# A change to a kernel

A Trainium2 kernel in Tile. Each change is traced through the code before it is run; then its result is given, and at the end why.

## The inputs

From the reference program:

~~~python
D_MODEL = 1024
BATCH = 1
SEQ = 1024
DEPTH = 1
GRID_W = 64
CTX_LEN = 256
MLSTM_HEADS = 4
MLSTM_DH = 128
MLSTM_W = MLSTM_HEADS * MLSTM_DH
MLSTM_CHUNK = 64
QK_CONV = 3
N_GATES = 4 * MLSTM_HEADS
ATTN_HEADS = 8
KV_HEADS = 2
ATTN_DH = 64
ATTN_W = ATTN_HEADS * ATTN_DH
KV_W = KV_HEADS * ATTN_DH
GQA_GROUP = ATTN_HEADS // KV_HEADS
WINDOW = 128
ATTN_BLOCK = 128
ROPE_BASE = 10000.0
ROPE_AXIS_PAIRS = ATTN_DH // 4
MIX_W = MLSTM_W + ATTN_W
IN_SPLITS = (2 * MLSTM_W, 3 * MLSTM_W, 4 * MLSTM_W, 4 * MLSTM_W + N_GATES,
             4 * MLSTM_W + N_GATES + ATTN_W, 4 * MLSTM_W + N_GATES + ATTN_W + KV_W)
IN_COLS = 4 * MLSTM_W + N_GATES + ATTN_W + 2 * KV_W
D_FF = 2816
FFN_CONV = 3
EPS = 1e-6
kernel_name = 'hymba_mlstm_swa_convglu_dit'
_drawn_inputs = setup_inputs
def setup_inputs(seed: int = 0) -> dict:
    key = jax.random.key(seed)
    ks = jax.random.split(key, 20)
    nrm = lambda k, shape, s: jax.random.normal(k, shape, jnp.float32) * s
    f_bias = jnp.linspace(3.0, 6.0, MLSTM_HEADS, dtype=jnp.float32)
    zero_h = jnp.zeros((MLSTM_HEADS,), jnp.float32)
    gate_base = jnp.stack([zero_h, f_bias, zero_h, f_bias]).reshape(-1)
    return {
        'x': nrm(ks[0], (BATCH, SEQ, D_MODEL), 1.0),
        'c': nrm(ks[1], (BATCH, D_MODEL), 1.0),
        'ctx': nrm(ks[2], (BATCH, CTX_LEN, D_MODEL), 1.0),
        'c_ctx': nrm(ks[3], (D_MODEL,), 1.0),
        'w_ada': nrm(ks[4], (DEPTH, D_MODEL, 6 * D_MODEL), 0.5 * D_MODEL ** -0.5),
        'b_ada': nrm(ks[5], (DEPTH, 6 * D_MODEL), 0.02),
        'norm_mix': 1.0 + nrm(ks[6], (DEPTH, D_MODEL), 0.02),
        'norm_ffn': 1.0 + nrm(ks[7], (DEPTH, D_MODEL), 0.02),
        'w_in': nrm(ks[8], (DEPTH, D_MODEL, IN_COLS), D_MODEL ** -0.5),
        'gate_b': gate_base[None, :] + nrm(ks[9], (DEPTH, N_GATES), 0.1),
        'qk_conv_w': nrm(ks[10], (DEPTH, QK_CONV, 2 * MLSTM_W), QK_CONV ** -0.5),
        'qk_conv_b': nrm(ks[11], (DEPTH, 2 * MLSTM_W), 0.02),
        'mlstm_norm': 1.0 + nrm(ks[12], (DEPTH, MLSTM_W), 0.02),
        'attn_sink': nrm(ks[13], (DEPTH, ATTN_HEADS), 0.5),
        'w_out': nrm(ks[14], (DEPTH, MIX_W, D_MODEL), MIX_W ** -0.5),
        'w_up': nrm(ks[15], (DEPTH, D_MODEL, 2 * D_FF), D_MODEL ** -0.5),
        'ffn_conv_w': nrm(ks[16], (DEPTH, FFN_CONV, D_FF), FFN_CONV ** -0.5),
        'ffn_conv_b': nrm(ks[17], (DEPTH, D_FF), 0.02),
        'w_down': nrm(ks[18], (DEPTH, D_FF, D_MODEL), D_FF ** -0.5),
        'final_norm': 1.0 + nrm(ks[19], (D_MODEL,), 0.02),
    }
def setup_inputs(seed=0):
    import zlib
    import numpy as np
    out = dict(_drawn_inputs(seed))
    spreads = {}
    factors = {'ctx': 3.172,
     'norm_mix': 8.0,
     'norm_ffn': 8.0,
     'qk_conv_b': 173.944,
     'mlstm_norm': 32.398,
     'attn_sink': 8.0,
     'ffn_conv_b': 23.414,
     'final_norm': 22.655}
    for name, (base, spread) in spreads.items():
        noise = np.random.default_rng([zlib.crc32(name.encode()), seed]).standard_normal(out[name].shape)
        drawn = base * np.exp(spread * noise) if base else spread * noise
        out[name] = jnp.asarray(drawn.astype(out[name].dtype))
    for name, factor in factors.items():
        out[name] = (out[name] * factor).astype(out[name].dtype)
    return out
~~~

## The kernel

This version passes the check below. Parts that the changes do not touch are left out, as marked.

~~~python
from contextlib import ExitStack
import numpy as np
import concourse.bass as bass
import concourse.tile as tile
from concourse import mybir
F32 = mybir.dt.float32
F32R = mybir.dt.float32r
BF16 = mybir.dt.bfloat16
AF = mybir.ActivationFunctionType
ALU = mybir.AluOpType
AX = mybir.AxisListType
PSUM = bass.MemoryType.PSUM
DRAM = bass.MemoryType.DRAM
P = 128
D = 1024
KT = D // P
SEQ = 1024
CTX = 256
NL = SEQ // P
NC = CTX // P
NCH = NL + NC
H = 4
DH = 128
AH = 8
KVH = 2
ADH = 64
FF = 2816
NF = FF // P
EPS = 1e-6
BIG = 1e30
XW = 272
PB = 6
RATE = 1.4
RATE3 = 0.37
QB = 2
GC = (-1, 1, 3, 5)
NA = 1
LAG = 2
LW3 = 12
FN = 7
TN = 5
SA = 2
LW = 5
WBS = (4, 4, 5, 6)
HB = 4
XB = 4
CUT = 4
MV = ((1, 3), (3,), (1, 3))
SP = {}
# ... lines 50 to 52 left out
    SP[_n] = (_o, _o + _w)
    _o += _w
NSP = _o
RW = {}
# ... lines 57 to 60 left out
NRW = _o
def build(tc, I, out, dbg=None):
    nc = tc.nc
    dbg = dbg or {}
    V, S, G, T = nc.vector, nc.scalar, nc.gpsimd, nc.tensor
    top = ExitStack()
    cp = top.enter_context(tc.tile_pool(name="cp", bufs=1))
    ident = cp.tile([P, P], F32, name="ident")
    identr = cp.tile([P, P], F32R, name="identr")
    identb = cp.tile([P, P], BF16, name="identb")
    ones = cp.tile([P, P], F32, name="ones")
    amask = cp.tile([P, 2, P], BF16, name="amask")
    nsink = cp.tile([P, AH], F32, name="nsink")
    sp = cp.tile([P, NSP], F32, name="sp")
    ada2 = cp.tile([P, 32], F32, name="ada2")
    scc = cp.tile([P, KT], F32, name="scc")
    eps_t = cp.tile([P, 1], F32, name="eps_t")
    cp.tile([P, 24], F32, name="pad")
    def spc(n, i=0, w=1):
        a = SP[n][0] + i
        return sp[:, a:a + w]
    def rwc(n, i=0, w=None):
        a, b = RW[n]
        return rw[:, a + i:(b if w is None else a + i + w)]
    nc.sync.dma_start(sp[:], I["sp"])
    nc.sync.dma_start(ident[:], I["cst"][:, 0])
    def dump(name, ap):
        if name in dbg:
            nc.sync.dma_start(dbg[name], ap)
    kvp = top.enter_context(tc.tile_pool(name="kvp", bufs=1, space=DRAM))
    kv_d = kvp.tile([NCH, P, 2 * P], F32, name="kv_d")
    q_d = kvp.tile([NL, P, AH, P], F32, name="q_d")
    row_d = kvp.tile([32, P], F32, name="row_d")
    x2_d = [kvp.tile([P, D], F32, name=f"x2_d{b}") for b in range(NL)]
    act_d = [kvp.tile([P, SEQ], F32, name=f"act_d{m}") for m in range(NF)]
    rstk = ExitStack()
    rp = rstk.enter_context(tc.tile_pool(name="rp", bufs=1, side="right"))
    ym = rp.tile([P, NL, 512], F32, name="ym")
    p1 = ExitStack()
    hps = [p1.enter_context(tc.tile_pool(name=f"hp{n}", bufs=1)) for n in range(2)]
    hl_ = lambda n: [hps[n].tile([P, KT, 512], F32R, name=f"hl{n}{i}", tag=f"hl{n}{i}") for i in range(2)]
    hl = [hl_(0)]
    cstk = ExitStack()
    sr = cstk.enter_context(tc.tile_pool(name="sr", bufs=2, side="right"))
    hcp = cstk.enter_context(tc.tile_pool(name="hcp", bufs=1, side="right"))
    hc = [hcp.tile([P, KT, CTX], F32R, name=f"hc{i}") for i in range(2)]
    def hsl(part, kt, c):
        if c < NC:
            return hc[part][:, kt, c * P:(c + 1) * P]
        c -= NC
        return hl[c // 4][part][:, kt, c % 4 * P:(c % 4 + 1) * P]
    st = p1.enter_context(tc.tile_pool(name="st", bufs=2))
    def load_split(src, w, rawf=None):
        hi, lo = (st.tile([P, KT, XW], F32R, name=n, tag=n)[:].rearrange("p a b -> p (a b)")[:, :KT * w]
                  .rearrange("p (k f) -> p k f", k=KT) for n in ("wh", "wl"))
        for q in range(2):
            ks = slice(4 * q, 4 * q + 4)
            raw = rawf() if rawf else sr.tile([P, 4, XW], F32, name="wr", tag="wr")
            nc.sync.dma_start(raw[:, :, :w], src[:, ks, :])
            S.copy(hi[:, ks, :w], raw[:, :, :w])
            V.tensor_tensor(out=lo[:, ks, :w], in0=raw[:, :, :w], in1=hi[:, ks, :w].bitcast(F32), op=ALU.subtract)
        return hi, lo
    pdk, pkk, plk, pa_ = (ExitStack() for _ in range(4))
    pd = pdk.enter_context(tc.tile_pool(name="pd", bufs=2, space=PSUM, side="right"))
    pk = pkk.enter_context(tc.tile_pool(name="pk", bufs=1, space=PSUM))
    pl = plk.enter_context(tc.tile_pool(name="pl", bufs=4, space=PSUM))
    xp = p1.enter_context(tc.tile_pool(name="xp", bufs=2))
    gates = xp.tile([P, NCH, 16], F32, name="gates", bufs=1)
    tri = xp.tile([P, 2, P], F32, name="tri", bufs=1)
    bigr = xp.tile([P, 2, P], F32R, name="bigr", bufs=1)
    rw = xp.tile([P, 536], F32, name="rw", bufs=1)
    rope = xp.tile([P, 2, NL, ADH], F32, name="rope", bufs=1)
    p0 = ExitStack()
    xt = p0.enter_context(tc.tile_pool(name="xt", bufs=1))
    xin = p0.enter_context(tc.tile_pool(name="xin", bufs=XB))
    xT = xt.tile([P, KT, NCH * P], F32, name="xT")
    ssum = xt.tile([P, NCH], F32, name="ssum")
    rstd = xt.tile([P, NCH], F32, name="rstd")
    sc = xt.tile([P, 2 * KT], F32, name="sc")
    arow = ym[:, 1]
    scp = ym[:, 2, 0:32 * KT].rearrange("p (k j) -> p k j", k=KT)
    sel = xt.tile([P, 2], F32, name="sel")
    modG = xt.tile([P, KT, 2], F32, name="modG")
    modS = xt.tile([P, KT, 2], F32, name="modS")
# ... lines 145 to 153 left out
    def x_load(c):
        xis[c] = xin.tile([P, D], F32, name="xi", tag="xi")
        src = I["ctx"][c * P:(c + 1) * P, :] if c < NC else I["x"][(c - NC) * P:(c - NC + 1) * P, :]
        nc.sync.dma_start(xis[c][:], src)
    def x_norm(c):
        xi = xis[c]
        S.activation(ym[:, 0].bitcast(BF16), xi[:], AF.Square, accum_out=ssum[:, c:c + 1])
        S.activation(rstd[:, c:c + 1], ssum[:, c:c + 1], AF.Sqrt, bias=eps_t[:], scale=1.0 / D)
        V.reciprocal(rstd[:, c:c + 1], rstd[:, c:c + 1])
        V.tensor_scalar(out=xi[:], in0=xi[:], scalar1=rstd[:, c:c + 1], scalar2=None, op0=ALU.mult)
    def x_trans(c):
        xi = xis.pop(c)
        for q in range(2):
            pts[c, q] = pl.tile([P, 4, P], F32, name="pt", tag="l")
            for k in range(4):
                kt = 4 * q + k
                T.transpose(pts[c, q][:, k, :], xi[:, kt * P:(kt + 1) * P], ident[:])
    def x_evac(c):
        for q, e in enumerate((S.copy, V.tensor_copy)):
            e(xT[:, 4 * q:4 * q + 4, c * P:(c + 1) * P], pts.pop((c, q))[:])
    def bc(ap, n):
        return ap.unsqueeze(2).broadcast_to([ap.shape[0], ap.shape[1], n])
    pas = {}
    def ada_piece(n, q, cut=1):
        if q == 0:
            pas[n] = pd.tile([P, 512], F32, name="pa", tag="d")
        pa = pas[n]
        if n == 1:
            wt = st.tile([P, KT, XW], F32R, name="wt", tag=("wh", "wl")[q])
            wa = wt[:].rearrange("p a b -> p (a b)")[:, 0:2048].bitcast(F32).rearrange("p (k f) -> p k f", k=4)
        else:
            if q == 0:
                was[n] = hps[1].tile([P, KT, 512], F32, name="wa", tag=("hl10", "hl11")[n == 2])
            wa = was[n][:, 4 * q:4 * q + 4]
        w = 4 // cut
        for i in range(cut):
            r0 = 512 * q + P * w * i
            nc.sync.dma_start(
                wa[:, w * i:w * i + w], I["w_ada"][r0:r0 + P * w, 512 * n:512 * n + 512].rearrange("(k p) f -> p k f", p=P))
        for k in range(4):
            T.matmul(pa[32 * k:32 * k + 32], scp[:, 4 * q + k], wa[:, k, :], start=q == 0, stop=q == 1)
        if q == 1:
            S.copy(arow, pa[:])
    was = {}
    def ada_vec(n):
        pm = pl.tile([P, 512], F32, name="pm", tag="l")
        for j in range(4):
            T.matmul(pm[:, 2 * j:2 * j + 2], arow[:, j * P:(j + 1) * P], sel[:], start=True, stop=True)
        half, dst = n % 2, (modS, modG)[n // 2]
        k4 = slice(4 * half, 4 * half + 4)
        V.tensor_tensor(out=dst[:, k4], in0=pm[:, 0:8].rearrange("p (j c) -> p j c", j=4),
                        in1=bc(spc(("bsh_a", "bsc_a")[n // 2], 4 * half, 4), 2), op=ALU.add)
        if n >= 2:
            V.scalar_tensor_tensor(out=dst[:, k4], in0=dst[:, k4], scalar=1.0, in1=bc(spc("nmix", 4 * half, 4), 2),
                                   op0=ALU.add, op1=ALU.mult)
    def modulate(half, grp):
        t0, w, j, dst = ((0, 256, 1, hc), (256, 512, 0, hl[0]), (768, 512, 0, hl[-1]))[grp]
        hhs = {}
        kts = [kt for kt in range(4 * half, 4 * half + 4)]
        kts.sort(key=lambda kt: kt % 4 not in MV[grp])
        for kt in kts:
            hhs[kt] = xin.tile([P, 512], F32, name="hh", tag="hh", bufs=HB)[:, :w]
            eng = V if kt % 4 in MV[grp] else G
            eng.tensor_scalar(out=hhs[kt], in0=xT[:, kt, t0:t0 + w], scalar1=modG[:, kt, j:j + 1],
                              scalar2=modS[:, kt, j:j + 1], op0=ALU.mult, op1=ALU.add)
        for kt in kts:
            S.copy(dst[0][:, kt, 0:w], hhs[kt])
            V.tensor_tensor(out=dst[1][:, kt, 0:w], in0=hhs[kt],
                            in1=dst[0][:, kt, 0:w].bitcast(F32), op=ALU.subtract)
    def mm3(ps, st_hi, st_lo, mv_hi, mv_lo, first, last):
        T.matmul(ps, st_hi, mv_hi, start=first, stop=False)
        T.matmul(ps, st_hi, mv_lo, start=False, stop=False)
        T.matmul(ps, st_lo, mv_hi, start=False, stop=last)
    pxs = {}
    def px_mm(c, kts):
        if kts[0] == 0:
            pxs[c] = pd.tile([P, 512], F32, name="px", tag="d")
        px = pxs[c]
        for kt in kts:
            mm3(px[:, :XW], hsl(0, kt, c), hsl(1, kt, c), wX[0][:, kt, :], wX[1][:, kt, :], kt == 0, kt == KT - 1)
    def px_out(c):
        px = pxs.pop(c)
        V.tensor_tensor(out=gates[:, c, :], in0=px[:, 0:16], in1=rwc("gate_b"), op=ALU.add)
        kv = xp.tile([P, 2 * P], F32, name="kv", tag="kv", bufs=3)
        if c < NC:
            S.copy(kv[:], px[:, 16:XW])
        else:
            S.copy(kv[:, P:], px[:, 16 + P:XW])
            kr = xp.tile([P, P], F32, name="kr", tag="kr")
            S.copy(kr[:], px[:, 16:16 + P])
            ta = xp.tile([P, 2, P], F32, name="ta", tag="ta", bufs=1)
            for i in range(2):
                G.tensor_tensor(out=ta[:, i].rearrange("p (h e) -> p h e", h=KVH),
                                in0=kr[:].rearrange("p (h e) -> p h e", h=KVH),
                                in1=rope[:, i, c - NC].unsqueeze(1).broadcast_to([P, KVH, ADH]), op=ALU.mult)
            tv = ta[:].rearrange("p i (a s j) -> p i a s j", s=2, j=16)
            kvv = kv[:, :P].rearrange("p (a s j) -> p a s j", s=2, j=16)
            G.tensor_tensor(out=kvv[:, :, 0], in0=tv[:, 0, :, 0], in1=tv[:, 1, :, 1], op=ALU.subtract)
            G.tensor_tensor(out=kvv[:, :, 1], in0=tv[:, 1, :, 0], in1=tv[:, 0, :, 1], op=ALU.add)
        nc.sync.dma_start(kv_d[c], kv[:])
    K0, K1 = range(4), range(4, 8)
    with tc.manual_schedule(engines={mybir.EngineType.PE, mybir.EngineType.DVE, mybir.EngineType.Activation, mybir.EngineType.Pool}):
        ada_piece(0, 0, cut=CUT)
        x_load(0); x_norm(0)
        ada_piece(0, 1)
        x_load(1); x_trans(0); x_norm(1); x_evac(0)
        ada_piece(2, 0)
        ada_vec(0)
        x_load(2); x_trans(1); x_norm(2); x_evac(1)
        ada_piece(2, 1)
        x_load(3); x_trans(2); x_norm(3); x_evac(2)
        ada_piece(1, 0)
        ada_vec(2)
        modulate(0, 0)
        x_load(4); x_trans(3); x_norm(4); x_evac(3)
        wX = load_split(I["w_x"], XW)
        ada_piece(1, 1)
        x_load(5); x_trans(4); x_norm(5); x_evac(4)
        ada_piece(3, 0)
        ada_vec(1)
        x_trans(5); x_evac(5)
        modulate(0, 1)
        ada_piece(3, 1)
        ada_vec(3)
        x_load(6); x_norm(6)
        nc.sync.dma_start(rw[:], I["rw"][0:1, 0:536].broadcast_to([P, 536]))
        px_mm(0, K0)
        px_mm(1, K0)
        modulate(1, 0)
        x_trans(6); x_evac(6)
        x_load(7); x_norm(7)
        hl.append(hl_(1))
        px_mm(0, K1); px_out(0)
        modulate(1, 1)
        px_mm(1, K1); px_out(1)
        x_trans(7); x_evac(7)
        nc.sync.dma_start(tri[:], I["cst"][:, 1:3])
        x_load(8); x_norm(8)
        nc.sync.dma_start(rope[:], I["rope"])
        px_mm(2, range(8)); px_out(2)
        x_trans(8); x_evac(8)
        x_load(9); x_norm(9)
        px_mm(3, range(8)); px_out(3)
        x_trans(9); x_evac(9)
        modulate(0, 2)
        wkq = load_split(I["w_h"][0, 0], 256)
        px_mm(4, range(8)); px_out(4)
        modulate(1, 2)
        px_mm(5, range(8)); px_out(5)
        bigf = xin.tile([P, D], F32, name="bigf", tag="xi")[:].rearrange("p (a b c) -> p a b c", a=4, b=2)
        nc.sync.dma_start(bigf[:, 0], I["cst"][:, 3:5])
# ... lines 305 to 311 left out
        for c in range(6, NCH):
            px_mm(c, range(8)); px_out(c)
    p0.close()
    mstk = ExitStack()
    gp = mstk.enter_context(tc.tile_pool(name="gp", bufs=1))
    qk = mstk.enter_context(tc.tile_pool(name="qk", bufs=2))
    tp = mstk.enter_context(tc.tile_pool(name="tp", bufs=2))
    astk = ExitStack()
    ap2 = astk.enter_context(tc.tile_pool(name="ap2", bufs=2))
    def g80(name, dt=F32):
        return gp.tile([P, 2, NCH, H], dt, name=name)
# ... lines 323 to 326 left out
    rr = gp.tile([40, 2, P], F32, name="rr")
    cm = gp.tile([40, 2, P], F32, name="cm")
    dg = gp.tile([40, 2, 40], F32, name="dg")
# ... lines 330 to 332 left out
    M_ = lf
# ... lines 334 to 336 left out
    def gate_chain():
# ... lines 338 to 353 left out
        pg = pl.tile([P, 512], F32, name="pg", tag="l")
# ... lines 355 to 361 left out
        pr = pl.tile([P, 512], F32, name="pr", tag="l")
# ... lines 363 to 370 left out
        pc = pl.tile([P, 512], F32, name="pc", tag="l")
# ... lines 372 to 396 left out
    def conv(dst, ps, w, cb):
        S.activation(dst, ps[:, :w], AF.Identity, bias=spc("qkc", cb + 3), scale=spc("qkc", cb + 1))
        V.scalar_tensor_tensor(out=dst[:, 1:w], in0=ps[:, 0:w - 1], scalar=spc("qkc", cb), in1=dst[:, 1:w],
                               op0=ALU.mult, op1=ALU.add)
        V.scalar_tensor_tensor(out=dst[:, 0:w - 1], in0=ps[:, 1:w], scalar=spc("qkc", cb + 2), in1=dst[:, 0:w - 1],
                               op0=ALU.mult, op1=ALU.add)
    def silu(dst, ps, w):
        S.activation(ps[:, :w], dst, AF.Tanh)
        V.scalar_tensor_tensor(out=dst, in0=ps[:, :w], scalar=1.0, in1=dst, op0=ALU.add, op1=ALU.mult)
    marks = []
    def heads():
        return (qk.tile([P, NCH * P], F32, name="kT", tag="kT"), qk.tile([P, SEQ], F32, name="qT", tag="qT"),
                qk.tile([P, NCH, DH + 1], F32, name="va", tag="va"))
    def dense(h, wkq, wvo, kT, qT, va):
        def kq(which):
            pp = pk.tile([P, SEQ], F32, name="pp", tag="pp")
            pc_ = pd.tile([P, 512], F32, name="pc_", tag="d") if which == 0 else None
# ... lines 414 to 435 left out
        def vo(b):
            pv = pd.tile([P, 512], F32, name="pv", tag="d")
            for kt in range(KT):
                mm3(pv[:, :256], hsl(0, kt, NC + b), hsl(1, kt, NC + b), wvo[0][0][:, kt, :256], wvo[0][1][:, kt, :256],
                    kt == 0, kt == KT - 1)
                if kt % 2:
                    yield 0.64
            S.copy(va[:, NC + b, 0:DH], pv[:, 0:DH])
            marks.append(V.tensor_copy(ym[:, b, h * DH:(h + 1) * DH], pv[:, DH:2 * DH]).ins)
            while later:
                silu(*later.pop())
# ... lines 447 to 450 left out
        pc_ = pd.tile([P, 512], F32, name="pc_", tag="d")
# ... lines 452 to 456 left out
        vct = xp.tile([P, CTX], F32, name="vct", tag="kv", bufs=3)
# ... lines 458 to 461 left out
        pt = pl.tile([P, 512], F32, name="pt", tag="l")
# ... lines 463 to 474 left out
    def mlstm(h, kT, qT, va):
        cbk = tp.tile([P, NL, DH + 1], F32, name="cbk", tag="cbk", bufs=1)
        kwf = tp.tile([P, NCH - 1, DH], F32, name="kwf", tag="kwf", bufs=1)
        hid = tp.tile([P, NL, DH], F32, name="hid", tag="hid", bufs=1)
        hss = tp.tile([P, NL], F32, name="hss", tag="hss")
# ... lines 480 to 483 left out
        def tr(c):
            pn = pl.tile([P, 512], F32, name="pn", tag="l")
            T.transpose(pn[:, 0:P], kT[:, c * P:(c + 1) * P], ident[:])
            kwb = None
            if c != NC:
                kwb = tp.tile([P, DH], F32, name="kwb", tag="kwb", bufs=3)
                kins[0] = S.activation(kwb[:], pn[:, 0:P], AF.Copy, scale=g1(gw, 1, c)).ins
            if c < NCH - 1:
                V.tensor_scalar(out=kwf[:, c], in0=pn[:, 0:P], scalar1=g1(gw, 0, c), scalar2=None, op0=ALU.mult)
            return pn, kwb
# ... lines 494 to 498 left out
        for i, c in enumerate(order[1][:-1]):
# ... lines 500 to 505 left out
            if c == 1:
                nx = tp.tile([P, E1], F32, name="cst", tag="cst")[:]
# ... lines 508 to 528 left out
        def step(c, ps):
            T.matmul(ps, kwf[:, c], va[:, c], start=True, stop=True)
            nx = tp.tile([P, E1], F32, name="cst", tag="cst")
            if cf[0] is None:
                V.tensor_copy(nx[:], ps)
            else:
                V.scalar_tensor_tensor(out=nx[:], in0=cf[0], scalar=g1(gd, 0, c), in1=ps, op0=ALU.mult, op1=ALU.add)
            cf[0] = nx[:]
        def first(c):
            b = c - NC
            dm = tp.tile([P, 4, P], F32R, name="dm", tag="dm")
# ... lines 540 to 542 left out
            pe = pl.tile([P, 512], F32, name="pe", tag="l")
# ... lines 544 to 548 left out
            ee = tp.tile([P, 2, P], F32, name="ee", tag="ee")
# ... lines 550 to 554 left out
        def second(c, ee):
            b = c - NC
            qs = qT[:, b * P:(b + 1) * P]
            pj = pl.tile([P, 512], F32, name="pj", tag="l")
            pi = pl.tile([P, 512], F32, name="pi", tag="l")
# ... lines 560 to 565 left out
            nm = tp.tile([P, 2, E1], F32, name="nm", tag="nm")
# ... lines 567 to 569 left out
            dn = tp.tile([P, 2], F32, name="dn", tag="dn")
# ... lines 571 to 577 left out
        for c in range(NC):
            pn = pl.tile([P, 512], F32, name="pn", tag="l")
# ... lines 580 to 589 left out
        def finish():
            S.activation(hss[:], hss[:], AF.Sqrt, bias=eps_t[:], scale=1.0 / DH)
            V.reciprocal(hss[:], hss[:])
            for b in range(NL):
                V.scalar_tensor_tensor(out=yv[:, b], in0=hid[:, b], scalar=hss[:, b:b + 1], in1=yv[:, b],
                                       op0=ALU.mult, op1=ALU.mult)
# ... lines 596 to 599 left out
    onesr = gp.tile([P, P], F32R, name="onesr")
    V.tensor_copy(onesr[:], ones[:])
    def ada_second(n):
        acc = ap2.tile([P, 512], F32, name="acc", tag="acc")
        for kt in range(KT):
            w2 = ap2.tile([P, 512], F32, name="w2", tag="w2")
# ... lines 606 to 612 left out
        pq = pl.tile([P, 512], F32, name="pq", tag="l")
# ... lines 614 to 617 left out
    def ada_next():
        if ada_todo:
            g = ada_second(ada_todo.pop(0))
            next(g)
            if ada_prev:
                next(ada_prev.pop())
            ada_prev.append(g)
        elif ada_prev:
            next(ada_prev.pop())
    def row(i):
        return row_d[8 * i:8 * i + 8, :].rearrange("(o a) b -> o (a b)", o=1).broadcast_to([P, D])
    def kprep(c):
        kb = xp.tile([P, KVH, 2, ADH], F32, name="kb", tag="kv", bufs=3)
        for i in range(2):
            nc.sync.dma_start(kb[:, :, i], kv_d[c][:, 0:P].rearrange("p (g e) -> p g e", g=KVH))
        yield
        pt = pO.tile([P, 512], F32, name="po", tag="o") if c % 2 else pU.tile([P, 2 * P], F32, name="u", tag="u")
        for g in range(KVH):
            T.transpose(pt[:, g * P:(g + 1) * P], kb[:, g].rearrange("p a e -> p (a e)"), ident[:])
        pv = pt[:, 0:256].rearrange("p (g s) -> p g s", g=KVH)
        hi, lo = (kT2[i][:, :, c * P:(c + 1) * P] for i in range(2))
        S.copy(hi, pv)
        V.tensor_tensor(out=lo, in0=pv, in1=hi.bitcast(F32), op=ALU.subtract)
    def qproj(i, b):
        px = pd.tile([P, 512], F32, name="px", tag="d")
# ... lines 643 to 647 left out
        if i == 0:
            zs.append(pq.tile([P, 2, 2 * P], F32, name="z", tag="p_", bufs=PB, padded_shape=[P, 2, 320]))
        qt = zs[b][:, i]
        S.activation(qt, px[:, :256], AF.Copy, scale=float(ADH) ** -0.5)
        ta = xp.tile([P, 2 * P], F32, name="ta3", tag="ta", bufs=1)
# ... lines 653 to 660 left out
    def qtrans(i, b):
        qs = pq.tile([P, 4, 2, ADH], F32R, name="qs", tag="qs", bufs=3)
        qh = zs[b][:, i].rearrange("p (h e) -> p h e", h=4)
        S.copy(qs[:, :, 0], qh)
        V.tensor_tensor(out=qs[:, :, 1], in0=qh, in1=qs[:, :, 0].bitcast(F32), op=ALU.subtract)
        yield
        pt = pl.tile([P, 512], F32, name="pt", tag="l")
        for j in range(4):
            T.transpose(pt[:, j * P:(j + 1) * P].bitcast(F32R), qs[:, j].rearrange("p a e -> p (a e)"), identr[:])
        QT = pq.tile([P, 4, P], F32R, name="QTo", tag="QTo", bufs=2)
        S.copy(QT[:], pt[:].rearrange("p (j q) -> p j q", j=4))
        nc.sync.dma_start(q_d[b][:, 4 * i:4 * i + 4, :], QT[:].bitcast(F32))
    def load_wo(kt, eng, pool, tag=None):
        raw = wm.tile([P, D], F32, name="wor", tag="wor", bufs=2)
        nc.sync.dma_start(raw[:], I["w_out"][kt * P:(kt + 1) * P, :])
        eng.tensor_tensor(out=raw[:], in0=raw[:], in1=rga[:], op=ALU.mult)
        hi, lo = (w4(F32R, "wo4") if tag else pool.tile([P, D], F32R, name=f"wo{n}{kt}") for n in "hl")
        S.copy(hi[:], raw[:])
        V.tensor_tensor(out=lo[:], in0=raw[:], in1=hi[:].bitcast(F32), op=ALU.subtract)
        return hi, lo
    def load_vv(k):
        raw = wm.tile([P, D], F32, name="wor", tag="wor", bufs=2)
        rv = raw[:, 0:5 * P].rearrange("p (c e) -> p c e", c=5)
        nc.sync.dma_start(rv, kv_d[5 * k:5 * k + 5, :, P:].rearrange("c p e -> p c e"))
        rv = rv.rearrange("p c (g e) -> p c g e", g=KVH)
        vh, vl = (vv[:, 5 * k:5 * k + 5, :, j * ADH:(j + 1) * ADH] for j in range(2))
        S.copy(vh, rv)
        V.tensor_tensor(out=vl, in0=rv, in1=vh.bitcast(F32), op=ALU.subtract)
    QTs = {}
    def load_q(b):
        QTs[b] = wm.tile([P, AH, P], F32R, name="QT", tag="QT", bufs=2)
        return nc.sync.dma_start(QTs[b][:].bitcast(F32), q_d[b]).ins
    zs, wos, kgens, loads = [], [], [], []
    qpend = []
    def push(g):
        next(g)
        qpend.append(g)
        if len(qpend) > LAG:
            next(qpend.pop(0), 0)
    qseq = [(i, b) for h_ in range(2) for i in range(2) for b in range(4 * h_, 4 * h_ + 4)]
    def qgen():
        for t, (i, b) in enumerate(qseq):
            yield from qproj(i, b)
            if t:
                push(qtrans(*qseq[t - 1]))
            for _ in range(-(-len(kgens) // max(2 * NL - 1 - t, 1))):
                push(kgens.pop(0))
            if loads:
                loads.pop(0)()
            if t == 2 * NL - 2:
                load_q(0)
# ... lines 712 to 726 left out
    for h in range(H):
# ... lines 728 to 730 left out
        else:
            wq = [load_split(I["w_q"][0], 256)]
            late = lambda: wq.append(load_split(I["w_q"][1], 256, lambda: pq.tile([P, 4, 256], F32, name="wr", tag="rga")))
# ... lines 734 to 736 left out
            prw = pl.tile([P, 512], F32, name="prw", tag="l")
            T.transpose(prw[:32, 0:P], ada2[:], ident[:])
            arw = ap2.tile([P, 512], F32, name="arw", tag="w2")
# ... lines 740 to 743 left out
            pq = rstk.enter_context(tc.tile_pool(name="pq", bufs=1, side="right"))
# ... lines 745 to 748 left out
        with tc.manual_schedule(engines={mybir.EngineType.PE}):
            rate = RATE if nh else RATE3
            for n, _ in enumerate(mlstm(h, *cur)):
                if n == (LW if nh else LW3):
                    late()
                    if h == H - 1:
                        rga = pq.tile([P, D], F32, name="rga", tag="rga")
# ... lines 756 to 765 left out
            if nh is None:
                mstk.close()
                plk.close()
                pl = pT = pa_.enter_context(tc.tile_pool(name="pT", bufs=2, space=PSUM))
                pO = pa_.enter_context(tc.tile_pool(name="pO", bufs=1, space=PSUM))
                pU = pa_.enter_context(tc.tile_pool(name="pU", bufs=1, space=PSUM))
                wm = rstk.enter_context(tc.tile_pool(name="wm", bufs=1, side="right"))
                kT2 = [wm.tile([P, KVH, NCH * P], F32R, name=f"kT2{i}") for i in range(2)]
                vv = wm.tile([P, NCH, KVH, P], F32R, name="vv")
# ... lines 775 to 785 left out
    yp = p2.enter_context(tc.tile_pool(name="yp", bufs=1))
    yTa = yp.tile([P, 4, SEQ], F32, name="yTa")
    wop = p2.enter_context(tc.tile_pool(name="wop", bufs=1))
    pb_ = ExitStack()
    t3 = pb_.enter_context(tc.tile_pool(name="t3", bufs=2, reuse_waits="tile"))
    xs = {}
    lastk = ExitStack()
    lw = lastk.enter_context(tc.tile_pool(name="lw", bufs=6))
    w4 = lambda dt, n: lw.tile([P, D], dt, name=n, tag="w4")
    x2t = lambda: lw.tile([P, D], F32, name="x2", tag="x2", bufs=2)
    t2 = pa_.enter_context(tc.tile_pool(name="t2", bufs=2))
    def wout_m(b):
        pt = pT.tile([P, 512], F32, name="pt", tag="l")
# ... lines 799 to 801 left out
        ph = t2.tile([P, 512], F32R, name="ymh", tag="ymh", bufs=1)
        pl_ = t2.tile([P, 512], F32R, name="yml", tag="yml", bufs=1)
# ... lines 804 to 809 left out
        for n in range(2):
            ns = slice(512 * n, 512 * n + 512)
            po = pO.tile([P, 512], F32, name="po", tag="o")
# ... lines 813 to 820 left out
    def wout_f(b):
        bs = slice(b * P, (b + 1) * P)
        yh = t2.tile([P, 4, P], F32R, name="yh", tag="ymh", bufs=1)
        yl = t2.tile([P, 4, P], F32R, name="yl", tag="yml", bufs=1)
        xb = t3.tile([P, D], F32, name="x2", tag="x2")
# ... lines 826 to 831 left out
        for n in range(2):
            ns = slice(512 * n, 512 * n + 512)
            po = pO.tile([P, 512], F32, name="po", tag="o")
# ... lines 835 to 841 left out
    class Pair:
        def __init__(self, b, g, r):
            self.b, self.g, self.r = b, g, r
            self.lb, self.hb = max(b - 1, 0), min(b + 1, NL - 1)
            self.nb = self.hb - self.lb + 1
            self.nk = CTX + self.nb * P
            self.nkb = 2 + self.nb
            self.h0 = 4 * g + 2 * r
            self.nm, self.ss = (t2.tile([P, 2], F32, name=n, tag=n, bufs=4) for n in ("nm2", "ss"))
            self.p, self.sv, self.pt, self.ph, self.pl = [None] * 2, [None] * 2, [None] * 3, [None] * 3, [None] * 3
        def S(self, j):
            b, g, nb = self.b, self.g, self.nb
            QT = QTs[b]
            h = self.h0 + j
            sps = pSs[j][0].tile([P, 1024], F32, name="sps", tag=pSs[j][1])
# ... lines 857 to 867 left out
        def mxo(self, j):
            V.tensor_reduce(out=self.nm[:, j:j + 1], in_=self.sv[j], axis=AX.X, op=ALU.max, negate=True)
            V.tensor_tensor(out=self.nm[:, j:j + 1], in0=self.nm[:, j:j + 1], in1=nsink[:, self.h0 + j:self.h0 + j + 1],
                             op=ALU.min)
        def ex(self, j):
            self.p[j] = pq.tile([P, 640], F32, name="p_", tag="p_", bufs=PB)
            S.activation(self.p[j][:, :self.nk], self.sv[j], AF.Exp, bias=self.nm[:, j:j + 1], scale=1.0,
                         accum_out=self.ss[:, j:j + 1])
        def nrm(self):
            sk = t2.tile([P, 2], F32, name="sk", tag="sk", bufs=4)
            V.tensor_tensor(out=sk[:], in0=self.nm[:], in1=nsink[:, self.h0:self.h0 + 2], op=ALU.subtract)
            S.activation(sk[:], sk[:], AF.Exp)
            V.tensor_tensor(out=self.ss[:], in0=self.ss[:], in1=sk[:], op=ALU.add)
            V.reciprocal(self.ss[:], self.ss[:])
            for j in range(2):
                w = slice(0, self.nk)
                G.tensor_scalar(out=self.p[j][:, w], in0=self.p[j][:, w], scalar1=self.ss[:, j:j + 1],
                                scalar2=1.0, op0=ALU.mult, op1=ALU.mult)
        def kr(self, i):
            return range(2 * i, min(2 * i + 2, self.nkb))
        def tr(self, i):
            if not self.kr(i):
                return
            self.pt[i] = pT.tile([P, 512], F32, name="pt", tag="l")
            for kk, kb in enumerate(self.kr(i)):
                for j in range(2):
                    T.transpose(self.pt[i][:, (2 * kk + j) * P:(2 * kk + j + 1) * P], self.p[j][:, kb * P:(kb + 1) * P],
                                ident[:])
        def hi(self, i):
            w = len(self.kr(i)) * 2 * P
            if w:
                self.ph[i] = pq.tile([P, 512], F32R, name="ph", tag="qs", bufs=3)
                S.copy(self.ph[i][:, :w], self.pt[i][:, :w])
        def lo(self, i):
            w = len(self.kr(i)) * 2 * P
            if w:
                self.pl[i] = pq.tile([P, 512], F32R, name="pl_", tag="QTo", bufs=2)
                V.tensor_tensor(out=self.pl[i][:, :w], in0=self.pt[i][:, :w], in1=self.ph[i][:, :w].bitcast(F32),
                                op=ALU.subtract)
        def pv(self, i):
            if i == 0:
                self.u = pU.tile([P, 2 * P], F32, name="u", tag="u")
            last = self.nkb - 1
            for m, part in enumerate((self.ph, self.pl)):
                for kk, kb in enumerate(self.kr(i)):
                    c = kb if kb < NC else self.lb + kb
                    T.matmul(self.u[:], vv[:, c, self.g], part[i][:, kk * 2 * P:(kk + 1) * 2 * P],
                             start=kb + m == 0, stop=kb == last and m == 1)
        def y1(self):
            self.ut = t2.tile([P, P], F32, name="ut", tag="ut", bufs=2)
            S.copy(self.ut[0:64], self.u[64:128, 0:P])
            S.copy(self.ut[64:128], self.u[0:64, P:2 * P])
        def y2(self):
            u, ut = self.u, self.ut
            yf = yTa[:, 2 * self.g + self.r, self.b * P:(self.b + 1) * P]
            V.tensor_tensor(out=yf[0:64], in0=u[0:64, 0:P], in1=ut[0:64], op=ALU.add)
            V.tensor_tensor(out=yf[64:128], in0=u[64:128, P:2 * P], in1=ut[64:128], op=ALU.add)
# ... lines 925 to 932 left out
    pSs = [(pk, "pp"), (pa_.enter_context(tc.tile_pool(name="pS", bufs=1, space=PSUM, side="right")), "s")]
    pairs = [(b, g, r) for b in range(NL) for g in range(KVH) for r in range(2)]
    live = {}
# ... lines 936 to 938 left out
    for t in range(len(pairs) + 2):
# ... lines 940 to 947 left out
        def slot(k=1.0):
            global_debt[0] += rate * k
            while fill and global_debt[0] >= 1.0:
                global_debt[0] -= 1.0
                try:
                    next(fill[0])
                except StopIteration:
                    fill.pop(0)
# ... lines 956 to 959 left out
        A = live.get(t, null)
        B = live.get(t - 1, null)
        C = live.get(t - 2, null)
# ... lines 963 to 1000 left out
    eW = top.enter_context(tc.tile_pool(name="eW", bufs=1, side="right", reuse_waits="tile"))
    hbp = rst2.enter_context(tc.tile_pool(name="hbp", bufs=1, side="right", reuse_waits="tile"))
    hB = [hbp.tile([P, 7, 4, 512], F32R, name=f"hB{i}") for i in range(2)]
    tbk = ExitStack()
    tbp = tbk.enter_context(tc.tile_pool(name="tbp", bufs=1, side="right", reuse_waits="tile"))
    B11, B21, B22, T1, T2, T3, T4 = range(7)
    def split2(hi, lo, src):
        S.copy(hi, src)
        V.tensor_tensor(out=lo, in0=src, in1=hi.bitcast(F32), op=ALU.subtract)
    er = eW.tile([P, 2, 512], F32, name="er")
    e0 = [eW.tile([P, 2, 512], F32R, name=f"e0{n}") for n in "hl"]
# ... lines 1012 to 1015 left out
    pA = pu.enter_context(tc.tile_pool(name="pA", bufs=2, space=PSUM, reuse_waits="tile"))
    pTk = ExitStack()
    pT = pTk.enter_context(tc.tile_pool(name="pT2", bufs=4, space=PSUM, reuse_waits="tile"))
    pOk = ExitStack()
    pO = pOk.enter_context(tc.tile_pool(name="pO2", bufs=2, space=PSUM, reuse_waits="tile"))
    ys, hns, rs, pts, raws, tbs = ({} for _ in range(6))
    sub = lambda e, o, x, y: e.tensor_tensor(out=o, in0=x, in1=y, op=ALU.subtract)
    yslice = lambda b: yTa[:, :, b * P:(b + 1) * P]
    def ysplit_h(b, eng=G):
        ys[b] = [t3.tile([P, 4, P], F32R, name=f"y{n}", tag=f"y{n}", bufs=3 if n == "h" else 2) for n in "hl"]
        eng.copy(ys[b][0][:], yslice(b)) if eng is S else eng.tensor_copy(ys[b][0][:], yslice(b))
    def ysplit_l(b):
        sub(V, ys[b][1][:], yslice(b), ys[b][0][:].bitcast(F32))
    def load_x(b):
        xs[b] = t3.tile([P, D], F32, name="x2", tag="x2")[:]
        nc.sync.dma_start(xs[b], x2_d[b][:])
    def wout_n(b, n):
        ns = slice(512 * n, 512 * n + 512)
        po = pO.tile([P, 512], F32, name="po", tag="o")
        yh, yl = ys[b]
        for kt in range(4):
            mm3(po[:], yh[:, kt], yl[:, kt], wos[4 + kt][0][:, ns], wos[4 + kt][1][:, ns], kt == 0, kt == 3)
        return lambda: V.tensor_tensor(out=xs[b][:, ns], in0=po[:], in1=xs[b][:, ns], op=ALU.add)
    def sq(b, n):
        if n == 0:
            hns[b] = t3.tile([P, D], F32, name="hn", tag="hn")
            rs[b] = t3.tile([P, 3], F32, name="r2", tag="r2")
        ns = slice(512 * n, 512 * n + 512)
        S.activation(hns[b][:, ns], xs[b][:, ns], AF.Square, accum_out=rs[b][:, n:n + 1])
        if n == 1:
            V.tensor_scalar(out=rs[b][:, 2:3], in0=rs[b][:, 0:1], scalar1=1.0 / D, scalar2=EPS, op0=ALU.mult, op1=ALU.add)
            S.activation(rs[b][:, 0:1], rs[b][:, 1:2], AF.Sqrt, bias=rs[b][:, 2:3], scale=1.0 / D)
    def norm_b(b, halves=False):
        V.reciprocal(rs[b][:, 0:1], rs[b][:, 0:1])
        if halves:
            S.activation(hns[b][:, 0:512], xs[b][:, 0:512], AF.Copy, scale=rs[b][:, 0:1])
            V.tensor_scalar(out=hns[b][:, 512:D], in0=xs[b][:, 512:D], scalar1=rs[b][:, 0:1], scalar2=None, op0=ALU.mult)
        else:
            S.activation(hns[b][:], xs[b], AF.Copy, scale=rs[b][:, 0:1])
    def trans(b):
        w = 2 if b == 4 else 4
        pts[b] = [pT.tile([P, 4, P], F32, name="pt", tag="t") for _ in range(KT // w)]
        if b == 4:
            pts[b] = pts[b][2:] + pts[b][:2]
        for kt in (4, 5, 6, 7, 0, 1, 2, 3) if b == 4 else range(KT):
            T.transpose(pts[b][kt // w][:, kt % w], hns[b][:, kt * P:(kt + 1) * P], ident[:])
    def evac(b):
        w = KT // len(pts[b])
        raws[b] = (tbp.tile([P, 2, 4, P], F32, name="raw00") if b == 0 else
                   er[:].rearrange("p a (k t) -> p a k t", k=4) if b == 4 else
                   tbp.tile([P, 2, 4, P], F32, name="raw", tag=f"raw{b // 4}", bufs=2 - b // 4))
        for kt in (4, 5, 6, 7, 0, 1, 2, 3) if b == 4 else range(KT):
            ga, sh = ada2[:, 16 + kt:17 + kt], ada2[:, 8 + kt:9 + kt]
            o, i_ = raws[b][:, kt // 4, kt % 4], pts[b][kt // w][:, kt % w]
            if kt // w % 2 == 0:
                S.activation(o, i_, AF.Identity, bias=sh, scale=ga)
            else:
                V.tensor_scalar(out=o, in0=i_, scalar1=ga, scalar2=sh, op0=ALU.mult, op1=ALU.add)
    def split(eng, b, blk, w, src, defer=False):
        ts = slice(b % 4 * P, b % 4 * P + P)
        hi, lo = (hB[i][:, blk:blk + w, :, ts] for i in range(2))
        (V.tensor_copy if defer else S.copy)(hi, src)
        rest = lambda: sub(eng, lo, src, hi.bitcast(F32))
        return rest if defer else rest()
    def sum1(b):
        sub(V, raws[b - 4][:, 0], raws[b][:, 0], raws[b - 4][:, 0])
    def sum2(b):
        tbs[b] = tbp.tile([P, 1, 4, P], F32, name="tb", tag="tb", bufs=2)
        sub(V, tbs[b][:, 0], raws[b][:, 1], raws[b - 4][:, 0])
    def sum34(b):
        sub(G, raws[b][:, 0], raws[b][:, 1], raws[b][:, 0])
        sub(G, raws[b - 4][:, 1], raws[b - 4][:, 1], tbs[b][:, 0])
    split_t1 = lambda b: split(V, b, T1, 1, raws[b - 4][:, 0:1])
    split_t2 = lambda b: split(V, b, T2, 1, tbs[b][:])
    def split34(b):
        split(V, b, T3, 1, raws[b][:, 0:1])
        split(V, b, T4, 1, raws[b - 4][:, 1:2])
    def prod(ps, wt, j, blk, first, last, kts=range(4)):
        for kt in kts:
            ks = slice(kt * P, kt * P + P)
            for (sw, part) in ((0, 0), (0, 1), (1, 0)):
                T.matmul(ps[:], wt[sw][:, j, ks], hB[part][:, blk, kt, :], start=first and kt == 0 and sw + part == 0,
                         stop=last and kt == 3 and sw == 1, skip_group_check=not first)
# ... lines 1099 to 1114 left out
        pp = order[i - 2] if i > 1 else 0 if i == 1 else None
# ... lines 1116 to 1126 left out
        lo = split(V if b == last else G, pp, B11, 2, raws[pp][:], True) if pp is not None and pp < 4 else None
# ... lines 1128 to 1149 left out
    ps_a = pA.tile([P, 512], F32, name="pa", tag="a")
# ... lines 1151 to 1159 left out
    a0p = top.enter_context(tc.tile_pool(name="a0p", bufs=1, reuse_waits="tile"))
    ar0 = a0p.tile([P, 512], F32, name="ar0")
    a0 = [a0p.tile([P, 512], F32R, name=f"a0{n}") for n in "hl"]
    f = ExitStack()
    fr = f.enter_context(tc.tile_pool(name="fr", bufs=1, reuse_waits="tile"))
    fw = f.enter_context(tc.tile_pool(name="fw", bufs=5, reuse_waits="tile"))
    add = lambda e, o, x, y: e.tensor_tensor(out=o, in0=x, in1=y, op=ALU.add)
    def load_R(m):
        R = fr.tile([P, 7, 512], F32, name="R", tag="R")
        nc.sync.dma_start(R[:, 0:4], I["w_up"][m].rearrange("p q k f -> p q (k f)"))
        return R
    def wsplit(R, i, w, eng=V):
        wt = [fw.tile([P, w, 512], F32R, name=f"w{n}{w}", tag=f"w{n}{w}", bufs=5 if w == 2 else 2) for n in "hl"]
        S.copy(wt[0][:], R[:, i:i + w])
        sub(eng, wt[1][:], R[:, i:i + w], wt[0][:].bitcast(F32))
        return wt
    def load_up(m):
        R = load_R(m)
        add(V, R[:, 4], R[:, 3], R[:, 2])
        sub(V, R[:, 5], R[:, 4], R[:, 0])
        sub(G, R[:, 3], R[:, 0], R[:, 3])
        sub(G, R[:, 6], R[:, 1], R[:, 5])
        return [wsplit(R, 0, 2), wsplit(R, 4, 2), wsplit(R, 2, 2), wsplit(R, 6, 1)]
    R = load_R(0)
# ... lines 1184 to 1186 left out
    ps_a2 = pA.tile([P, 512], F32, name="pa2", tag="a")
# ... lines 1188 to 1203 left out
    pB = pu.enter_context(tc.tile_pool(name="pB", bufs=6, space=PSUM, reuse_waits="tile"))
    newp = lambda pool, n, t: pool.tile([P, 512], F32, name=n, tag=t)
# ... lines 1206 to 1219 left out
    fs = f.enter_context(tc.tile_pool(name="fs", bufs=2, reuse_waits="tile"))
    def upm(m, W):
        w = lambda i: spc("ffc", 4 * m + i)
        h1, h2_ = slice(0, 512), slice(512, 1024)
        u2 = fs.tile([P, 512], F32, name="u2", tag="u2")
        u3 = fs.tile([P, 512], F32, name="u3", tag="u3", bufs=1)
        av = fs.tile([P, SEQ], F32, name="av", tag="av", bufs=1)
        vt = fs.tile([P, 512], F32, name="vt", tag="vt", bufs=1)
        tt = fs.tile([P, SEQ], F32, name="tt", tag="tt")
        if m == 0:
            a, (c_, b_, f_, e_, d_) = ar0, (ps0[n] for n in "cbfed")
            u2b = fs.tile([P, 512], F32, name="u2b", tag="u2")
# ... lines 1232 to 1238 left out
        else:
            sn = fs.tile([P, 512], F32, name="sn", tag="sn")
# ... lines 1241 to 1264 left out
        return nc.sync.dma_start(act_d[m][:], tt[:]).ins
    def fetch(m, half, raw, wd, ar, ac):
        nc.sync.dma_start(raw, I["w_down"][m * P:(m + 1) * P, :])
        split2(wd[0], wd[1], raw)
        got = nc.sync.dma_start(ar[:], act_d[m][:, 512 * half:512 * half + 512]).ins
        split2(ac[0][:], ac[1][:], ar[:])
        return wd, ac, got
    W = None
    for m in range(NF):
        nW = load_up(m + 1) if m + 1 < NF else None
        stored = upm(m, W)
        W = nW
# ... lines 1277 to 1281 left out
    gr = g.enter_context(tc.tile_pool(name="gr", bufs=4, reuse_waits="tile"))
    gw = g.enter_context(tc.tile_pool(name="gw", bufs=8, reuse_waits="tile"))
    go = g.enter_context(tc.tile_pool(name="go", bufs=2, reuse_waits="tile"))
    gfr = go.tile([P, D], F32, name="gfr", bufs=1)
    fnr = go.tile([P, D], F32, name="fnr", bufs=1)
    def load_dn(m, half):
        if m + half == 0:
            return first
        raw = gr.tile([P, D], F32, name="dr", tag="dr")
        wd = [gw.tile([P, D], F32R, name=f"d{n}", tag=f"d{n}") for n in "hl"]
        ar = gr.tile([P, 512], F32, name="ar", tag="ar")
        ac = [gw.tile([P, 512], F32R, name=f"a{n}", tag=f"a{n}") for n in "hl"]
        return fetch(m, half, raw[:], [w[:] for w in wd], ar, ac)
    HEAD, TAIL = 4, 5
    def finale(b, acc, last):
        with tc.issue_after(begun[8]):
            xb = go.tile([P, D], F32, name="x2", tag="x2")
            nc.sync.dma_start(xb[:], x2_d[b][:])
        jk = go.tile([P, D], F32, name="jk2", tag="jk2", bufs=1)
        r2 = go.tile([P, 3], F32, name="r2", tag="r2")
        o = go.tile([P, D], F32, name="o", tag="o")
# ... lines 1303 to 1326 left out
    for half in range(2):
        accs, wds = {}, {}
        def load(m):
            if m not in wds:
                wds[m] = load_dn(m, half)
                if half == 0 and m:
                    begun[m] = wds[m][2]
        def mm(b, m, cols=(0, 1)):
            load(m)
            wd, ac = wds[m][:2]
            if b not in accs:
                accs[b] = [(pA if 2 * b + n >= 6 else pB).tile([P, 512], F32, name="pd_", tag="a" if 2 * b + n >= 6 else "b")
                           for n in range(2)]
            js = slice(b * P, b * P + P)
            for n in cols:
                ns = slice(512 * n, 512 * n + 512)
                mm3(accs[b][n][:], ac[0][:, js], ac[1][:, js], wd[0][:, ns], wd[1][:, ns], m == 0, m == NF - 1)
# ... lines 1344 to 1393 left out
    def put(n, a):
        sp[:, SP[n][0]:SP[n][1]] = a
# ... lines 1396 to 1425 left out
def kernel(**inputs):
# ... lines 1427 to 1431 left out
    for n, a in packed.items():
        a = np.ascontiguousarray(a)
        arrays[f"in_{n}_dram"] = a
        aps[n] = nc.dram_tensor(f"in_{n}_dram", a.shape, mybir.dt.from_np(a.dtype), kind="ExternalInput").ap()
    o = nc.dram_tensor("out_0_dram", (SEQ, D), F32, kind="ExternalOutput").ap()
# ... lines 1437 to 1441 left out
~~~

## The check

Each version is built for the chip and then run in the instruction-level simulator with its race detector on. The run must end, and the outputs must be finite and agree with the reference within bounds. A version can fail by a data race, a semaphore race, a deadlock, NaN or inf, wrong values, a read of memory that it has not written, or a refusal by the build. The simulator fills memory that was never written with NaN and refuses most reads of bytes that still belong to an earlier tile. Tile gives a tile its slot at its first write; tiles of one tag take their slots in the order in which the code first writes them, while other ready work may be reordered; a deadlock over slots is found when the kernel is built.

## Change 1, to the kernel above

~~~diff
--- before.py
+++ after.py
@@ -110,16 +110,29 @@
         c -= NC
         return hl[c // 4][part][:, kt, c % 4 * P:(c % 4 + 1) * P]
     st = p1.enter_context(tc.tile_pool(name="st", bufs=2))
-    def load_split(src, w, rawf=None):
+    def load_split(src, w, rawf=None, split=True):
         hi, lo = (st.tile([P, KT, XW], F32R, name=n, tag=n)[:].rearrange("p a b -> p (a b)")[:, :KT * w]
                   .rearrange("p (k f) -> p k f", k=KT) for n in ("wh", "wl"))
-        for q in range(2):
-            ks = slice(4 * q, 4 * q + 4)
-            raw = rawf() if rawf else sr.tile([P, 4, XW], F32, name="wr", tag="wr")
-            nc.sync.dma_start(raw[:, :, :w], src[:, ks, :])
+        raws = {}
+        def load(q):
+            raws[q] = rawf() if rawf else sr.tile([P, 4, XW], F32, name="wr", tag="wr")
+            nc.sync.dma_start(raws[q][:, :, :w], src[:, 4 * q:4 * q + 4, :])
+        def cut(q):
+            ks, raw = slice(4 * q, 4 * q + 4), raws[q]
             S.copy(hi[:, ks, :w], raw[:, :, :w])
             V.tensor_tensor(out=lo[:, ks, :w], in0=raw[:, :, :w], in1=hi[:, ks, :w].bitcast(F32), op=ALU.subtract)
-        return hi, lo
+        if split:
+            for q in range(2):
+                load(q)
+                cut(q)
+            return hi, lo
+        for q in range(2):
+            load(q)
+        def rest():
+            for q in range(2):
+                cut(q)
+            return hi, lo
+        return rest
     pdk, pkk, plk, pa_ = (ExitStack() for _ in range(4))
     pd = pdk.enter_context(tc.tile_pool(name="pd", bufs=2, space=PSUM, side="right"))
     pk = pkk.enter_context(tc.tile_pool(name="pk", bufs=1, space=PSUM))
@@ -174,10 +187,7 @@
     def bc(ap, n):
         return ap.unsqueeze(2).broadcast_to([ap.shape[0], ap.shape[1], n])
     pas = {}
-    def ada_piece(n, q, cut=1):
-        if q == 0:
-            pas[n] = pd.tile([P, 512], F32, name="pa", tag="d")
-        pa = pas[n]
+    def ada_load(n, q, cut=1):
         if n == 1:
             wt = st.tile([P, KT, XW], F32R, name="wt", tag=("wh", "wl")[q])
             wa = wt[:].rearrange("p a b -> p (a b)")[:, 0:2048].bitcast(F32).rearrange("p (k f) -> p k f", k=4)
@@ -190,11 +200,16 @@
             r0 = 512 * q + P * w * i
             nc.sync.dma_start(
                 wa[:, w * i:w * i + w], I["w_ada"][r0:r0 + P * w, 512 * n:512 * n + 512].rearrange("(k p) f -> p k f", p=P))
+        wps[n, q] = wa
+    def ada_mm(n, q):
+        if q == 0:
+            pas[n] = pd.tile([P, 512], F32, name="pa", tag="d")
+        pa, wa = pas[n], wps.pop((n, q))
         for k in range(4):
             T.matmul(pa[32 * k:32 * k + 32], scp[:, 4 * q + k], wa[:, k, :], start=q == 0, stop=q == 1)
         if q == 1:
             S.copy(arow, pa[:])
-    was = {}
+    was, wps = {}, {}
     def ada_vec(n):
         pm = pl.tile([P, 512], F32, name="pm", tag="l")
         for j in range(4):
@@ -252,51 +267,56 @@
             G.tensor_tensor(out=kvv[:, :, 1], in0=tv[:, 1, :, 0], in1=tv[:, 0, :, 1], op=ALU.add)
         nc.sync.dma_start(kv_d[c], kv[:])
     K0, K1 = range(4), range(4, 8)
-    with tc.manual_schedule(engines={mybir.EngineType.PE, mybir.EngineType.DVE, mybir.EngineType.Activation, mybir.EngineType.Pool}):
-        ada_piece(0, 0, cut=CUT)
-        x_load(0); x_norm(0)
-        ada_piece(0, 1)
-        x_load(1); x_trans(0); x_norm(1); x_evac(0)
-        ada_piece(2, 0)
-        ada_vec(0)
-        x_load(2); x_trans(1); x_norm(2); x_evac(1)
-        ada_piece(2, 1)
-        x_load(3); x_trans(2); x_norm(3); x_evac(2)
-        ada_piece(1, 0)
-        ada_vec(2)
+    with tc.manual_schedule(engines={mybir.EngineType.PE, mybir.EngineType.DVE, mybir.EngineType.Activation,
+                                     mybir.EngineType.Pool, mybir.EngineType.SP}):
+        ada_load(0, 0, CUT); x_load(0)
+        ada_load(0, 1); x_load(1)
+        ada_load(2, 0); x_load(2)
+        ada_load(2, 1); x_load(3)
+        ada_load(1, 0)
+        ada_mm(0, 0); x_norm(0)
+        ada_mm(0, 1); x_trans(0); x_norm(1); x_evac(0)
+        x_load(4)
+        ada_mm(2, 0); ada_vec(0); x_trans(1); x_norm(2); x_evac(1)
+        wX = load_split(I["w_x"], XW, split=False)
+        x_load(5); ada_load(1, 1)
+        ada_mm(2, 1); x_trans(2); ada_vec(2); x_norm(3); x_evac(2)
+        ada_load(3, 0); ada_load(3, 1)
         modulate(0, 0)
-        x_load(4); x_trans(3); x_norm(4); x_evac(3)
-        wX = load_split(I["w_x"], XW)
-        ada_piece(1, 1)
-        x_load(5); x_trans(4); x_norm(5); x_evac(4)
-        ada_piece(3, 0)
-        ada_vec(1)
+        wX = wX()
+        ada_mm(1, 0); x_trans(3); x_norm(4); x_evac(3)
+        x_load(6)
+        px_mm(0, K0)
+        ada_mm(1, 1); x_trans(4); x_norm(5); x_evac(4)
+        nc.sync.dma_start(rw[:], I["rw"][0:1, 0:536].broadcast_to([P, 536]))
+        x_load(7)
+        ada_mm(3, 0); ada_vec(1)
+        px_mm(1, K0)
         x_trans(5); x_evac(5)
         modulate(0, 1)
-        ada_piece(3, 1)
-        ada_vec(3)
-        x_load(6); x_norm(6)
-        nc.sync.dma_start(rw[:], I["rw"][0:1, 0:536].broadcast_to([P, 536]))
-        px_mm(0, K0)
-        px_mm(1, K0)
+        ada_mm(3, 1); ada_vec(3)
+        hl.append(hl_(1))
         modulate(1, 0)
+        x_norm(6)
+        x_load(8)
         x_trans(6); x_evac(6)
-        x_load(7); x_norm(7)
-        hl.append(hl_(1))
+        x_norm(7)
         px_mm(0, K1); px_out(0)
         modulate(1, 1)
         px_mm(1, K1); px_out(1)
         x_trans(7); x_evac(7)
+        x_load(9)
+        x_norm(8)
         nc.sync.dma_start(tri[:], I["cst"][:, 1:3])
-        x_load(8); x_norm(8)
         nc.sync.dma_start(rope[:], I["rope"])
+        wkq = load_split(I["w_h"][0, 0], 256, split=False)
         px_mm(2, range(8)); px_out(2)
         x_trans(8); x_evac(8)
-        x_load(9); x_norm(9)
+        x_norm(9)
         px_mm(3, range(8)); px_out(3)
         x_trans(9); x_evac(9)
         modulate(0, 2)
-        wkq = load_split(I["w_h"][0, 0], 256)
+        wkq = wkq()
         px_mm(4, range(8)); px_out(4)
         modulate(1, 2)
         px_mm(5, range(8)); px_out(5)
~~~

### Trace

1. The hunks, in the diff's order.
 - `load_split` gains `split=True`. With False it issues both raw DMAs (tag `wr`, bufs 2) and returns `rest`, which cuts later. Tags `wh` and `wl` (bufs 2) are touched.
 - `ada_piece` becomes `ada_load` (weight tile and DMA, stored in `wps[n, q]`) and `ada_mm` (PSUM tile `pa`, tag `d`, four matmuls, `S.copy(arow, pa[:])` at q == 1).
 - `was, wps = {}, {}`.
 - The prologue's schedule adds SP to the engines kept in code order. It hoists loads, moves `px_mm(0, K0)` ahead of `ada_mm(1, 1)`, and puts `px_mm(1, K0)` between `ada_mm(3, 0)` and `ada_mm(3, 1)`. Tags `xi`, `d`, `l`, `wh`, `wl`, `wr`, `hl10` and `hl11` are touched.

2. `load_split`, default path. Each trip still runs `load(q)` then `cut(q)`, with `ks` = 0..3 and 4..7, and `lo` still subtracts the rounded `hi`. The `late` callers, one of them with `rawf`, keep their two values. The deferred callers do `wX = wX()` and `wkq = wkq()`, so `wX[0]` is a tile view before `px_mm(0, K0)` reads it. This closes on those rebinding lines.

3. Do the deferred raws fit? `wr` has two slots. `load(0)` and `load(1)` for wX take both; `cut(0)` and `cut(1)` release them at `wX = wX()`. The wkq loads stand later in code order on SP and wait only for those cuts. No cut of wX waits on a wkq DMA.

4. Tags `wh` and `wl`. Writes of `wh` come in the order wt(1,0), wX hi, wkq hi. The third needs wt(1,0) freed, and `ada_mm(1, 0)` reads it long before. For `wl`, the DMA of wt(1,1) and the first cut of wX lo occupy two slots; wkq lo needs one back after `ada_mm(1, 1)`, which precedes it. Closed by the schedule's own order.

5. Weight tiles in `hps[1]`, bufs 1. n = 0 uses `hl10`, n = 2 uses `hl11`, n = 3 uses `hl10` again. `ada_load(3, 0)` stands after `ada_mm(0, 1)`, the last reader of n = 0. `hl.append(hl_(1))` comes after `ada_mm(3, 1)`, and its tiles are first written in `modulate(0, 2)`. `ada_load(3, 1)` reuses `was[3]` made at q == 0. The order holds.

6. `xi` has XB = 4 slots, and SP now waits in code order. `x_load(4)` needs tile 0 back: `x_trans(0)` is earlier. `x_load(5)` needs tile 1: `x_trans(1)` is earlier. `x_load(6)` follows `x_trans(2)`, `x_load(7)` follows `x_trans(3)`, `x_load(8)` follows `x_trans(4)`, and `x_load(9)` follows `x_trans(5)`. None of these transposes needs a DMA placed behind the waiting load.

7. `arow` and the mod tiles. The copies into `arow` occur for n = 0, 2, 1, 3. `ada_vec(0)` precedes `ada_mm(2, 1)`, `ada_vec(2)` precedes `ada_mm(1, 1)`, and `ada_vec(1)` precedes `ada_mm(3, 1)`. Each vector is read before it is overwritten. `modulate(0, 0)` needs n = 0 and 2, both present; `modulate(1, 0)` follows `ada_vec(3)`. `px_mm(0, K0)` reads `hc` for kt 0..3, written by `modulate(0, 0)`.

8. Tag `l`, bufs 4. After `ada_mm(2, 1)`, `x_trans(2)` takes two and `ada_vec(2)` one. The earlier pair is evacuated by `x_evac(1)`. There is room, and every evacuation precedes further need.

9. Tag `d`: `pd` is opened with `bufs=2`. Its users in PE order:
 - `ada_mm(0, 0)`: pas[0], slot 0; closed by the copy in `ada_mm(0, 1)`.
 - `ada_mm(2, 0)`: pas[2], slot 1; closed in `ada_mm(2, 1)`.
 - `ada_mm(1, 0)`: pas[1], one slot. Live: 1.
 - `px_mm(0, K0)`: `kts[0] == 0`, so pxs[0]. Live: pas[1], pxs[0] = 2.
 - `ada_mm(1, 1)`: pas[1] is copied and freed. Live: pxs[0].
 - `ada_mm(3, 0)`: pas[3]. Live: pxs[0], pas[3] = 2.
 - `px_mm(1, K0)`: `pxs[c] = pd.tile(...)`, a third tile, with two slots.

10. Can either of the two holders be released without `px_mm(1, K0)` having run? pas[3] is written again by the four matmuls of `ada_mm(3, 1)`, then read by `S.copy(arow, pa[:])` there. Those matmuls stand after `px_mm(1, K0)` on PE. pxs[0] is written again by `px_mm(0, K1)` and read in `px_out(0)`, also later on PE.

11. Could the builder let PE go past the blocked matmul? The block is `tc.manual_schedule(engines={mybir.EngineType.PE, ...})`, so PE keeps the written order. The Trainium skill's TensorE page also states that only LDWEIGHTS is pulled ahead, while MATMULs stay in program order. Hence the first matmul of `px_mm(1, K0)` waits for a slot that only matmuls behind it can free.

12. Was this cycle in the version before? There, `ada_piece(3, 1)` finished pas[3] before `px_mm(0, K0)` and `px_mm(1, K0)`, so only pxs[0] and pxs[1] were live together: two tiles, two slots. The interleaving creates the third. The later `px_mm(2, range(8))` follows `px_out(1)` and would have been fine.

13. Lines left out between the definitions and the schedule (145 to 153) precede this block; the printed allocations alone already exceed the slots. Nothing on other engines shortens the life of pas[3] or pxs[0].

14. Weighing: the loads, `arow`, `xi`, `wr`, `wh`/`wl` and `hl10` changes all close. Tag `d` does not: three accumulators overlap in two PSUM slots and PE order is fixed, on every schedule. The forecast is a slot deadlock, expected to be found at build time, before any value is computed.

Verdict before the run: it deadlocks (chance of passing: 2 in 100).

### Result

The version deadlocked.

~~~text
DeadlockException: Deadlock detected!
Tile px_379 (needed by I-380, InstMatmult from kernel.py::239) is waiting for a slot of tag 'd' of pool 'pd' (bufs=2); all of that tag's slots are held by pa_368, px_331.
If the tiles on a line above must be live at the same time, raise bufs= for their tag or give some of them another tag.
  line 1457, in kernel: with tile.TileContext(nc) as tc:
~~~

## Trying a fix

Steps 9 and 10 already found it. In the message, `pa_368` is pas[3], `px_331` is pxs[0], and `px_379`, needed by I-380, is pxs[1], held back by `bufs=2`. The repair must let `ada_mm(3, 1)` free pas[3] before `px_mm(1, K0)` claims a slot.

~~~diff
--- before.py
+++ after.py
@@ -292,8 +292,8 @@
         x_load(7)
         ada_mm(3, 0); ada_vec(1)
-        px_mm(1, K0)
         x_trans(5); x_evac(5)
         modulate(0, 1)
         ada_mm(3, 1); ada_vec(3)
+        px_mm(1, K0)
         hl.append(hl_(1))
         modulate(1, 0)
~~~

The copy into `arow` in `ada_mm(3, 1)` frees pas[3] before `px_mm(1, K0)`, leaving pxs[0] and pxs[1] in two slots until their `px_out` calls. `px_mm(1, K1)` still follows. No tile or byte is added. What remains is a fault that the build error hid, most plausibly on SP, now kept in code order through lines left out; the printed `xi`, `l`, `wr`, `wh` and `wl` orders recount without a cycle. Chance of passing: 88 in 100.

The patched version passed the check.

The patched version passed, so the build finds no cycle over slots and the outputs agree; it was not run on a chip. The run tested the whole patched version, so it proves no hunk alone. Moving `px_mm(1, K0)` behind `ada_mm(3, 1); ada_vec(3)` cures the fault. The word "must" in the try is too strict: by the same count of tag `d`, holding back `px_mm(0, K0)` behind `ada_mm(3, 1)` instead would leave only pas[3] and pxs[1] in the two slots at `px_mm(1, K0)`. It gives up that call's place between the two halves of n = 3; the early `px_mm(0, K0)` and the hoisted loads stay.

## Why change 1 failed

The deciding rule comes from the code and the message: tag `d` of pool `pd` has `bufs=2`, and PE keeps its written order inside `tc.manual_schedule`. A matmul that first writes a new tile therefore needs a slot that is free, or that is released without any work that stands behind the matmul on PE.

The earlier code was protected because `ada_piece(3, 1)` ran before either `px_mm`.

On a chip. The build stops while the instructions are being ordered, so no program exists and nothing reaches a chip.

The trace in hindsight. Steps 9 and 10 decided the case and hold: the recount of tag `d` is the one that the message reports. Step 12 names correctly what protected the earlier order, and step 13 rightly rests nothing on the left-out lines. The patched version keeps the hoisted loads, the deferred cuts and the `arow` order, and it passes the check, which supports steps 2 to 8 for that version.

To carry over. When a reordering interleaves accumulations that were back to back, count the live PSUM tiles of each tag at every first matmul in the fixed PE order against `bufs`, and, where the tag is full, check that at least one holder's last matmul and copy do not depend on work behind that point.
